# A change to a kernel

A Trainium2 kernel in raw Bass. Each change is traced through the code before it is run; then its result is given, and at the end why.

## The inputs

From the reference program:

~~~python
D_MODEL = 1024
BATCH = 1
SEQ = 512
DEPTH = 2
PLE_DIM = 256
HEAD_DIM = 64
SB_WIDTH = D_MODEL // 4
SB_HEADS = SB_WIDTH // HEAD_DIM
MLA_WIDTH = D_MODEL // 2
MLA_HEADS = MLA_WIDTH // HEAD_DIM
MLA_NOPE_DIM = 64
MLA_ROPE_DIM = 32
MLA_V_DIM = HEAD_DIM
MLA_Q_RANK = 384
MLA_KV_RANK = 256
CONV_WIDTH = D_MODEL // 4
CONV_K = 3
MIX_WIDTH = SB_WIDTH + MLA_WIDTH + CONV_WIDTH
IN_SIZES = (SB_WIDTH, SB_WIDTH, SB_WIDTH,
            MLA_Q_RANK, MLA_KV_RANK, MLA_ROPE_DIM,
            CONV_WIDTH, CONV_WIDTH, CONV_WIDTH)
IN_WIDTH = sum(IN_SIZES)
D_FF = 2816
Q_BLOCK = 128
ROPE_BASE = 10000.0
EPS = 1e-6
NEG_INF = -1e30
N_HEADS_A = 12
N_KV_A = 4
IDX_HEADS = 8
IDX_DIM = 64
IDX_ROPE_DIM = 32
TOPK_MAX = 256
DIL_PATTERNS = ((128, 1), (512, 4), (2048, 16))
HEADS_PER_DIL = 4
N_MEM_HEADS = 4
MEM_TOKENS = 256
D_FF_2 = ((8 * D_MODEL // 3 + 255) // 256) * 256
BLK = 128
ROPE_THETA = 10000.0
NEG = -1e30
A_IN = sum(A_SIZES)
B_IN = sum(B_SIZES)
def setup_inputs(seed=0):
    out = dict(first_inputs(seed))
    for name, value in second_inputs(seed + 1).items():
        if name != "x":
            out[name + "_2"] = value
    return out
def setup_inputs(seed=0):
    import zlib
    import numpy as np
    out = dict(_drawn_inputs(seed))
    spreads = {}
    factors = {'g_mla_q': 6.565,
     'g_mla_kv': 4.512,
     'g_ple_pre': 3.488,
     'l0_norm_mix_2': 7.922,
     'l0_norm_mem_2': 8.0,
     'l0_norm_ffn_2': 7.766,
     'l1_norm_mix_2': 8.0,
     'l1_norm_mem_2': 22.373,
     'l1_norm_ffn_2': 21.551}
    for name, (base, spread) in spreads.items():
        noise = np.random.default_rng([zlib.crc32(name.encode()), seed]).standard_normal(out[name].shape)
        drawn = base * np.exp(spread * noise) if base else spread * noise
        out[name] = __import__('jax').numpy.asarray(drawn.astype(out[name].dtype))
    for name, factor in factors.items():
        out[name] = (out[name] * factor).astype(out[name].dtype)
    return out
~~~

## The kernel

This version passes the check below. Parts that the changes do not touch are left out, as marked.

~~~python
from contextlib import ExitStack, contextmanager
import numpy as np
import concourse.bass as bass
from concourse import mybir
P = 128
D, S, DEPTH = 1024, 512, 2
KD = D // P
QB = S // P
PLE = 256
HD = 64
FF = 2816
KF = FF // P
QR, KVR = 384, 256
KQ, KKV = QR // P, KVR // P
MH, NOPE, ROPE = 8, 64, 32
MQ = NOPE + ROPE
SBH = 4
# ... lines 18 to 21 left out
EPS = 1e-6
# ... lines 23 to 29 left out
IN_A, IN_DSA, IN_DIL = 18, 18, 20
# ... lines 31 to 33 left out
V_MQ, V_MKV, V_CONV = 64, 67, 69
NV = V_CONV + 6
W_FFN0, W_MIX1, W_FFN1, W_FINAL, W_MEM0, W_MEM1, W_FIRST = range(0, 56, 8)
W_INV = 56
NW = W_INV + 3
C_ID, C_TRI, C_ONEN, C_PMLA, C_PFULL, C_PIDX = range(0, 6 * P, P)
# ... lines 40 to 45 stand in the diff
TWO_PI = 2.0 * np.pi
PI_A = float(np.float32(6.28125))
PI_B = float(int((TWO_PI - PI_A) * 2 ** 20) / 2 ** 20)
PI_C = float(TWO_PI - PI_A - PI_B)
ROUND = 12582912.0
class Counts:
# ... lines 52 to 60 left out
    def full(self, s, k=1):
        self.items[s.name] = self.items.get(s.name, 0) + k
        return self._value(s) + self.credit.get(s.name, 0)
    def room(self, s, k=1):
        self.items[s.name] = self.items.get(s.name, 0) + k
        return self._value(s)
    def now(self, s):
        return self._value(s) + self.credit.get(s.name, 0)
    @contextmanager
    def loop(self, n):
        self.calls += 1
        key = (str(self.e.engine), self.calls)
        self.e.nop(nofuse=True)
        with self.e.Fori(0, n) as i:
            before = dict(self.items)
            self.loops.append((i, self.trips.get(key, {})))
            yield i
            self.loops.pop()
        per = {s: v - before.get(s, 0) for s, v in self.items.items()}
        self.trips[key] = per
        for s, v in per.items():
            self.items[s] = before.get(s, 0) + n * v
def program(nc, A, trips):
# ... lines 84 to 90 left out
    def sb(name, shape, dt=F32, offset=None):
        n = int(np.prod(shape[1:])) * (2 if dt == BF16 else 4)
        o = region(-(-n // 32) * 32) if offset is None else offset
        return nc.alloc_sbuf_tensor_at(name, list(shape), dt, offset=o)
    KB = 1024
    X = sb("X", [P, KD, S])
    HH = sb("HH", [P, KD, S], F32R)
    HL = sb("HL", [P, KD, S], F32R)
    raw = sb("raw", [P, 2, TILES * P])
    WH = sb("WH", [P, 2, TILES * P], F32R)
    WL = sb("WL", [P, 2, TILES * P], F32R)
    RS = sb("RS", [P, S])
    RY = sb("RY", [P, S])
    YSS = sb("YSS", [P, S])
    XSS = YSS
    SQ = sb("SQ", [P, 2, S])
    T = sb("T", [P, 2, S])
    TLo = region(2 * KB)
    TL = sb("TL", [P, S], offset=TLo)
    Yo = region(16 * KB)
    Y = sb("Y", [P, KD, S], offset=Yo)
    GS, US = Y[:, 0:2], Y[:, 2:4]
    cf = sb("cf", [P, NC_F])
    mb = sb("mb", [P, NM], BF16)
    identb = sb("identb", [P, P], BF16)
    VALL = sb("VALL", [P, DEPTH * NV + NW])
    VL = sb("VL", [P, NV])
    tabM = sb("tabM", [P, 2, S])
    POS2 = sb("POS2", [P, S])
    zero = sb("zero", [P, 1])
    epsc, lnsc = sb("epsc", [P, 1]), sb("lnsc", [P, 1])
    stat = sb("stat", [P, 4, 4])
    top8 = sb("top8", [P, QB, 8])
    WIT = sb("WIT", [P, QB, IDXH])
# ... lines 125 to 127 left out
    PROJ = sb("PROJ", [P, 20, S], offset=ar)
    QM = sb("QM", [P, MH, S], offset=ar + 40 * KB)
    tabF = sb("tabF", [P, 2, S], offset=ar + 40 * KB)
    tabI = sb("tabI", [P, 2, S], offset=ar + 44 * KB)
    score = [sb(f"score{b}", [P, (b + 1) * P], offset=ar + 48 * KB + b * (b + 1) * 256) for b in range(QB)]
    SEL = [sb(f"SEL{b}", [P, (b + 1) * P], BF16, offset=ar + 53 * KB + b * (b + 1) * 128) for b in range(QB)]
    CH = sb("CH", [P, KQ + KKV, S], F32R, offset=ar + 56 * KB)
    CL = sb("CL", [P, KQ + KKV, S], F32R, offset=ar + 66 * KB)
    NH = sb("NH", [P, KD, MEM], F32R, offset=ar + 56 * KB)
# ... lines 137 to 143 stand in the diff
    PRAW = sb("PRAW", [P, 2, S], offset=ar + 48 * KB)
# ... lines 145 to 153 stand in the diff
    MS_Y, MS_X = PD[:, 0], PD[:, 1]
    credit = {}
    def sem(name, start=0):
        credit[name] = start
        return ctx.enter_context(nc.semaphore(name))
    landed = [sem("w_landed0"), sem("w_landed1")]
# ... lines 160 to 166 stand in the diff
    act_step = sem("act_step")
    x_ready = sem("x_ready")
    hh_ready, hl_ready = sem("hh_ready"), sem("hl_ready")
# ... lines 170 to 178 left out
    pj_done = sem("pj_done", 2)
    vt_ready, vt_done = sem("vt_ready"), sem("vt_done", 2)
    z_ready, zl_ready, zsp_ready, e_ready, w_ready = map(sem, ("z_ready", "zl_ready", "zsp_ready", "e_ready", "w_ready"))
    sbo_ready = sem("sbo_ready")
    cv_ready = sem("cv_ready")
# ... lines 184 to 190 stand in the diff
    key_shared = sem("key_shared")
    part_done = sem("part_done")
    lg_ready, lr_ready, lr_used = sem("lg_ready"), sem("lr_ready"), sem("lr_used", 2)
# ... lines 194 to 196 left out
    tab_arg, tab_ok = sem("tab_arg"), sem("tab_ok")
    out_done = sem("out_done")
    ident, tri, onen = cf[:, C_ID:C_ID + P], cf[:, C_TRI:C_TRI + P], cf[:, C_ONEN:C_ONEN + P]
# ... lines 200 to 205 stand in the diff
                n = (b + 1) * P
                q = QM[0:MQ, h, b * P:(b + 1) * P]
                yield h, q, [(PROJ[0:MQ, h, 0:n], mb[:, M_CAUSAL:M_CAUSAL + P], b * P, 0, n)], \
                    [VTM[:, j, h * HD:(h + 1) * HD] for j in range(b + 1)], slice(b * P, (b + 1) * P)
# ... lines 210 to 251 left out
    def row_width(row):
        return max(seg[-2] + seg[-1] for seg in row[2])
    def groups(values):
# ... lines 255 to 270 stand in the diff
            return [([KVM[:, 2 + c, b * P:(b + 1) * P] for b in range(MB)], VMEM[:, :, c * P:(c + 1) * P]) for c in range(2)]
        out = [([PROJ[:, 4 + c, b * P:(b + 1) * P] for b in range(QB)], VT[:, 0, :, c * P:(c + 1) * P]) for c in range(2)]
# ... lines 273 to 278 stand in the diff
    sb_bank = lambda b: (PA, PA, PB, PB)[b][:, b % 2, 0:S - b * P]
    block = ctx.enter_context(nc.Block())
    @block.sync
    def _(sp):
        n = Counts(sp, credit, trips)
        with n.loop(PIECES // 2) as i:
            for j in range(2):
                sp.wait_ge(w_split, n.room(w_split))
                sp.dma_start(raw[:, j], A["w"][bass.ds(2 * i + j, 1)].rearrange("a p n -> p (a n)")).then_inc(landed[j], 16)
        for k in range(KD):
            sp.wait_ge(yb_ready, DEPTH * KD + k + 1)
            sp.dma_start(A["out"][k], Y[:, k]).then_inc(out_done, 16)
        sp.wait_ge(out_done, 16 * KD)
    @block.gpsimd
    def _(pool):
        n = Counts(pool, credit, trips)
        pool.sem_inc(w_split, 2)
        pool.memset(zero[:], 0.0).then_inc(w_hi, 1)
        pool.wait_ge(w_hi, n.full(w_hi))
        pool.sem_inc(xs_used, 2)
# ... lines 299 to 305 left out
        def split_all(pieces, tiles=TILES):
# ... lines 307 to 309 left out
        def first_two_and_squares(tiles=TILES):
# ... lines 311 to 313 left out
        def sum_squares():
            for k in range(KD):
                pool.wait_ge(xs_ready, n.full(xs_ready))
                if k == 0:
                    ins = pool.tensor_tensor(XSS[:], SQ[:, 0], zero[:, 0:1].broadcast_to([P, S]), ALU.subtract)
                else:
                    ins = pool.tensor_tensor(XSS[:], XSS[:], SQ[:, k % 2], ALU.add)
# ... lines 321 to 350 left out
    def _(pe):
        n = Counts(pe, credit, trips)
        pe.sem_inc(piece_used, 2)
        def piece(slot, out, hi, lo, tiles, start=True, stop=True, cols=(0, P), first_tile=0, done=piece_used):
            for t in range(tiles):
                w = slice((first_tile + t) * P + cols[0], (first_tile + t) * P + cols[1])
                pe.matmul(out, WH[:, slot, w], hi[:, t], start=start and t == 0, stop=False)
                pe.matmul(out, WL[:, slot, w], hi[:, t], start=False, stop=False)
                mm = pe.matmul(out, WH[:, slot, w], lo[:, t], start=False, stop=stop and t == tiles - 1)
            if done is not None:
                mm.then_inc(done, 1)
        def first_pair(out0, out1):
            pe.wait_ge(w_split, n.full(w_split, 2))
            for k in range(KD):
# ... lines 365 to 367 left out
                for slot, out in enumerate((out0, out1)):
                    pe.matmul(out, WH[:, slot, w], HH[:, k], start=a, stop=False)
                    pe.matmul(out, WL[:, slot, w], HH[:, k], start=False, stop=False)
                    mm = pe.matmul(out, WH[:, slot, w], HL[:, k], start=False, stop=z)
# ... lines 372 to 407 left out
        def squares(k, width=S, out=MS_X):
            for i in range(k):
                pe.wait_ge(sq_ready, n.full(sq_ready))
                pe.matmul(out[:, 0:width], onen, SQ[:, i % 2, 0:width],
                          start=i == 0, stop=i == k - 1).then_inc(sq_used, 1)
        def project(pieces, rest=0):
            def pair(reused):
                for j in range(2):
                    if reused:
                        pe.wait_ge(pj_done, n.room(pj_done))
                    pe.wait_ge(w_split, n.full(w_split))
# ... lines 419 to 425 left out
        def to_tokens(which):
            pe.wait_ge(pj_done, n.now(pj_done))
            pe.wait_ge(rot_done, n.now(rot_done))
            pe.wait_ge(pt_done, n.now(pt_done))
            for v, (src, dst) in enumerate(v_list(which)):
                pe.wait_ge(vt_done, n.room(vt_done))
                bank = PC[:, v % 2]
# ... lines 433 to 445 stand in the diff
                pe.wait_ge(zsp_ready, n.full(zsp_ready))
                for k in range(b, QB):
                    o = sb_bank(b)[:, (k - b) * P:]
                    mm = pe.matmul(o, tri if k == b else onen, SBL[:, sb_at(k):sb_at(k) + sb_w(k)], start=False,
                                   stop=k == QB - 1, skip_group_check=True)
                mm.then_inc(e_ready, 1)
            def pv(h):
                pe.wait_ge(w_ready, w_base + QB * (h + 1))
                for b in range(QB):
                    o = PD[64 * (h % 2):64 * (h % 2) + 64, h // 2, b * P:S]
# ... lines 456 to 482 stand in the diff
            for v, (src, rows, tab, perm) in enumerate(rope_list(which)):
                pe.wait_ge(rot_done, n.room(rot_done))
                j = v % 2
                pe.matmul(PC[0:rows, j], cf[0:rows, perm:perm + rows], src[0:rows], start=True, stop=True).then_inc(rot_ready, 1)
        def attend(which):
            rows = RAN[which]()
            pe.wait_ge(rot_done, n.now(rot_done))
            pe.wait_ge(vt_done, n.now(vt_done))
            pe.wait_ge(ol_ready, n.now(ol_ready))
            exp_base, out_base = n.now(p_exp), n.now(ol_ready)
            turned = 0
            def scores(i):
                h, q, segs, values, cols = rows[i]
# ... lines 496 to 498 left out
                for seg in segs:
                    qa, key, mask, at_mask, at_key, w = (q, *seg) if q is not None else seg
                    mm = pe.matmul(bank[:, at_key:at_key + w], qa, key, start=at_key % S == 0, stop=mask is None, skip_group_check=True)
                    if mask is not None:
                        mm = pe.matmul(bank[:, at_mask:at_mask + mask.shape[-1]], identb[:], mask, start=False, stop=True,
# ... lines 504 to 514 left out
            def weigh(i):
                nonlocal weighed
                h, q, segs, values, cols = rows[i]
# ... lines 518 to 522 left out
                for b, v in enumerate(values):
                    mm = pe.matmul(o, v, slot(PRT, i, deep)[:, b * P:(b + 1) * P], start=b == 0, stop=b == len(values) - 1,
# ... lines 525 to 537 left out
        def out_projection(normed=True):
            pe.wait_ge(ol_ready, n.now(ol_ready))
            pe.wait_ge(pt_done, n.now(pt_done))
            with n.loop(KD // 2):
                for j in range(2):
                    output_room(normed)
                    pe.wait_ge(w_split, n.full(w_split))
# ... lines 545 to 547 left out
        def memory_heads():
            squares(KD, MEM, out=PB[:, 0])
            pe.wait_ge(ch_ready, n.full(ch_ready, KD))
            pe.wait_ge(cl_ready, n.full(cl_ready, KD))
            for c in range(4):
                pe.wait_ge(pj_done, n.room(pj_done))
# ... lines 554 to 568 stand in the diff
            pe.wait_ge(key_shared, n.full(key_shared))
            attend("mla")
            out_projection()
            ffn()
            n.full(x_ready, 2 * KD)
            pe.wait_ge(p_ready, n.full(p_ready, 2))
            pe.wait_ge(pj_done, n.now(pj_done))
            for m in range(KD):
                pe.wait_ge(pj_done, n.room(pj_done))
                if m % 4 == 0:
                    pe.wait_ge(w_split, n.full(w_split))
                piece(m // 4, PA[:, m % 2], PH, PL, 2, first_tile=2 * (m % 4), done=piece_used if m % 4 == 3 else part_done)
            pe.wait_ge(pj_done, n.now(pj_done))
# ... lines 582 to 585 left out
        for kind in ("dsa", "dil"):
# ... lines 587 to 609 left out
            else:
                pe.wait_ge(ol_ready, n.now(ol_ready))
                pe.wait_ge(pt_done, n.now(pt_done))
                with n.loop(KD // 4):
                    for j in range(4):
                        output_room(False)
                        if j % 2 == 0:
                            pe.wait_ge(w_split, n.full(w_split))
# ... lines 618 to 621 left out
    def _(act):
        n = Counts(act, credit, trips)
        def load(dst, src, s):
# ... lines 625 to 633 stand in the diff
        def tables_for(what):
            act.nop(nofuse=True)
            if what == LOG_EXP:
                act.preload_act_table_set(what)
            else:
                act.preload_act_table(what)
        def rstd(src, out, size, ready, extra=0.0, w=S):
            act.activation(TL[:, 0:w], src[:, 0:w], ACT.Ln, scale=-1.0 / size, bias=epsc[:, 0:1]).then_inc(act_step, 1)
            act.wait_ge(act_step, n.full(act_step))
            act.activation(out[:, 0:w], TL[:, 0:w], ACT.Exp, scale=-0.5, bias=0.0 if not extra else lnsc[:, 0:1]).then_inc(ready, 1)
        def pre_norm(gain, first=False, embedding=False):
            for k in range(KD):
                if not first:
                    act.wait_ge(x_ready, n.full(x_ready))
                if gain is not None:
                    act.activation(HH[:, k], X[:, k], ACT.Copy, scale=gain(k)).then_inc(hh_ready, 1)
                act.wait_ge(xs_used, n.room(xs_used))
                act.activation(SQ[:, k % 2], X[:, k], ACT.Square).then_inc(xs_ready, 1)
            if embedding:
                act.wait_ge(p_in, n.full(p_in, 16))
                act.activation(PH[:], PRAW[:], ACT.Copy).then_inc(p_ready, 1)
            act.wait_ge(xms_ready, n.full(xms_ready))
            rstd(MS_X, RS, D, rs_ready)
        def residual(gain, layer=None):
# ... lines 658 to 663 left out
        def squares(chunks, bank, size, out, extra=0.0, w=S):
            for k, c in enumerate(chunks):
                act.wait_ge(sq_used, n.room(sq_used))
                act.activation(SQ[:, k % 2, 0:w], c, ACT.Square).then_inc(sq_ready, 1)
            act.wait_ge(sq_used, n.now(sq_used))
            rstd(bank, out, size, rc_ready, extra, w)
        def ffn(normed=True):
            tables_for(ACT.Silu)
            with n.loop(KF // 2) as i:
                for j in range(2):
# ... lines 674 to 677 left out
                    act.activation(HIDH[:, bass.ds(2 * i + j, 1)].rearrange("p a n -> p (a n)"), US[:, j], ACT.Copy).then_inc(hidh_ready, 1)
# ... lines 679 to 686 left out
        def output(i, j, src, pieces):
            act.wait_ge(piece_used, n.full(piece_used, pieces))
            act.nop(nofuse=True)
            act.activation(Y[:, bass.ds(2 * i + j, 1)].rearrange("p a n -> p (a n)"), src, ACT.Copy)
            act.wait_ge(yss_step, n.room(yss_step))
            act.activation(SQ[:, j], src, ACT.Square).then_inc(ysq_ready, 1)
        def to_tokens(which):
            for v, (src, dst) in enumerate(v_list(which)):
                act.wait_ge(vt_ready, n.full(vt_ready))
                bank = PC[:, v % 2, 0:len(src) * P].rearrange("p (b c) -> p b c", c=P)
                act.activation(dst, bank, ACT.Copy).then_inc(vt_done, 1)
# ... lines 698 to 705 stand in the diff
                act.wait_ge(act_step, n.full(act_step))
                act.activation(e, e, ACT.Ln, bias=1.0).then_inc(zl_ready, 1)
            def weight(u):
                h, b = SB_UNITS[u]
                act.wait_ge(e_ready, n.full(e_ready))
# ... lines 711 to 721 stand in the diff
        def attend(which):
            rows = RAN[which]()
            used_base, turned = n.now(pv_done), 0
            deep, late = ring(which)
            for i in range(len(rows) + late + 1):
# ... lines 727 to 732 left out
                if 0 <= k < len(rows):
                    if k >= deep:
                        act.wait_ge(pv_done, used_base + k - deep + 1)
                    for g, m in groups(rows[k][3]):
                        act.wait_ge(pt_ready, n.full(pt_ready))
                        act.activation(slot(PRT, k, deep)[:, g * P:(g + m) * P], PC[:, turned % 2, 0:m * P], ACT.Copy).then_inc(pt_done, 1)
                        turned += 1
                if k > 0 and k % 8 == 0:
                    h = rows[k - 1][0]
                    act.wait_ge(pv_done, used_base + k)
                    act.activation(HH[:, O_AT[which] + h // 2], PD[:, (h // 2) % 2], ACT.Copy).then_inc(oh_ready, 1)
            n.full(pv_done, len(rows))
        def table(tab):
# ... lines 746 to 755 stand in the diff
            residual(lambda k: v_col(V_PRE_MIX + k))
# ... lines 757 to 770 stand in the diff
            with n.loop(KD // 2) as i:
                for j in range(2):
                    output(i, j, PC[:, j], 1)
            residual(lambda k: v_col(V_PRE2 + k))
# ... lines 775 to 779 left out
            with n.loop(KD // 2) as i:
                for j in range(2):
                    act.wait_ge(pj_done, n.full(pj_done))
                    act.activation(T[:, j], T[:, j], ACT.Sigmoid).then_inc(sg_ready, 1)
                    act.wait_ge(yb_ready, n.full(yb_ready))
                    act.wait_ge(yss_step, n.room(yss_step))
                    act.nop(nofuse=True)
                    act.activation(SQ[:, j], Y[:, bass.ds(2 * i + j, 1)].rearrange("p a n -> p (a n)"), ACT.Square).then_inc(ysq_ready, 1)
            tables_for(LOG_EXP)
            residual(lambda k: v_col(V_NEXT + k))
        for kind in ("dsa", "dil"):
# ... lines 791 to 816 left out
            act.wait_ge(piece_used, n.full(piece_used, KD if kind == "dsa" else KD // 2))
# ... lines 818 to 821 left out
    def _(dve):
        n = Counts(dve, credit, trips)
        for s in (yss_step, gu_free, pj_done, mla_done, rot_done, lr_used):
            dve.sem_inc(s, credit[s.name])
        dve.sem_inc(sq_used, 2)
        dve.sem_inc(pt_done, 2)
        def step(ins):
            ins.then_inc(dve_step, 1)
            dve.wait_ge(dve_step, n.full(dve_step))
        def low_part(k, gain):
            dve.wait_ge(hh_ready, n.full(hh_ready))
            dve.scalar_tensor_tensor(out=HL[:, k], in0=X[:, k], scalar=gain(k), in1=HH[:, k],
                                     op0=ALU.mult, op1=ALU.subtract).then_inc(hl_ready, 1)
# ... lines 835 to 853 stand in the diff
                    if per[j]:
                        dve.wait_ge(piece_used, n.full(piece_used, per[j]))
                    else:
                        dve.wait_ge(part_done, n.full(part_done))
                    x = X[:, bass.ds(2 * i + j, 1)].rearrange("p a n -> p (a n)")
                    dve.tensor_tensor(x, x, PC[:, j], ALU.add).then_inc(x_ready, 1)
# ... lines 860 to 865 left out
        def add_squares(j):
            dve.wait_ge(ysq_ready, n.full(ysq_ready))
            dve.tensor_tensor(YSS[:], YSS[:], SQ[:, j], ALU.add).then_inc(yss_step, 1)
            dve.wait_ge(yss_step, n.full(yss_step))
        def ffn(normed=True):
            dve.wait_ge(rs_ready, n.full(rs_ready))
            with n.loop(KF // 2) as i:
                for j in range(2):
                    dve.wait_ge(piece_used, n.full(piece_used))
                    dve.tensor_tensor(GS[:, j], PA[:, j], RS[:], ALU.mult).then_inc(gs_ready, 1)
                    dve.wait_ge(piece_used, n.full(piece_used))
                    dve.tensor_tensor(US[:, j], PB[:, j], RS[:], ALU.mult).then_inc(gu_free, 1)
                    dve.wait_ge(gu_free, n.full(gu_free))
                    dve.wait_ge(sg_ready, n.full(sg_ready))
                    dve.tensor_tensor(US[:, j], US[:, j], GS[:, j], ALU.mult).then_inc(hf_ready, 1)
# ... lines 881 to 887 left out
        def outputs():
            clear_sum()
            with n.loop(KD // 2):
                for j in range(2):
                    add_squares(j)
        def evacuate(first, count, scale=1.0):
# ... lines 894 to 899 stand in the diff
                first, count = 2, count - 2
            if count:
# ... lines 902 to 918 stand in the diff
        def low_of(src, c):
            dve.wait_ge(oh_ready, n.full(oh_ready))
# ... lines 921 to 927 stand in the diff
                step(dve.tensor_scalar(y, g, tap(2), None, ALU.mult))
# ... lines 929 to 936 stand in the diff
                j = v % 2
                dve.tensor_tensor(T[0:rows, j], PC[0:rows, j], tab[0:rows, 1], ALU.mult).then_inc(dve_step, 1)
                n.full(dve_step)
# ... lines 940 to 965 stand in the diff
            deep, late = ring(which)
            for i in range(len(rows) + late + 1):
                if i < len(rows):
                    dve.wait_ge(s_ready, n.full(s_ready))
                    dve.tensor_reduce(stat[:, i % deep, 0:1], score_bank(i, deep)[:, 0:row_width(rows[i])], AX.X, ALU.max,
                                      negate=True).then_inc(nm_ready, 1)
                if 1 <= i <= len(rows):
# ... lines 973 to 975 left out
                    dve.tensor_scalar(p, p, st[:, 2:3], None, ALU.mult).then_inc(p_norm, 1)
# ... lines 977 to 979 left out
        def select():
            for i in range((QB - 1) * IDXH):
# ... lines 982 to 984 left out
                if h == 0:
                    ins = dve.tensor_scalar(score[b][:], T[:, i % 2, 0:w], WIT[:, b, h:h + 1], None, ALU.mult)
                else:
                    ins = dve.scalar_tensor_tensor(out=score[b][:], in0=T[:, i % 2, 0:w], scalar=WIT[:, b, h:h + 1],
# ... lines 989 to 995 left out
            for turn_ in range(TOPK // 8):
                for b in range(1, QB):
                    dve.max(top8[:, b], score[b][:]).then_inc(dve_step, 1)
                dve.wait_ge(dve_step, n.full(dve_step, QB - 1))
                for b in range(1, QB):
                    dve.match_replace(score[b][:], top8[:, b], score[b][:], TAKEN).then_inc(dve_step, 1)
                dve.wait_ge(dve_step, n.full(dve_step, QB - 1))
            for b in range(1, QB):
                dve.tensor_scalar(SEL[b][:], score[b][:], TAKEN / 2, NEG, ALU.is_gt, ALU.mult).then_inc(sel_ready, 1)
        def table(pos, inv, tab):
            x, y = T[:, 0], T[:, 1]
            for t, (quarter, shift) in enumerate(((0.25, np.pi / 2), (0.0, 0.0))):
                step(dve.tensor_scalar(x, pos[:], w_col(W_INV + inv), None, ALU.mult))
                step(dve.tensor_scalar(y, x, 1.0 / TWO_PI, quarter, ALU.mult, ALU.add))
                step(dve.tensor_scalar(y, y, ROUND, None, ALU.add))
                step(dve.tensor_scalar(y, y, ROUND, None, ALU.subtract))
                for part in (PI_A, PI_B, PI_C):
                    step(dve.scalar_tensor_tensor(out=x, in0=y, scalar=-part, in1=x, op0=ALU.mult, op1=ALU.add))
# ... lines 1014 to 1031 stand in the diff
            dve.tensor_scalar(VL[:, 0:16], VALL[:, bass.ds(layer * NV, 16)], 0.5, None, ALU.mult)
            dve.tensor_scalar(VL[:, 16:], VALL[:, bass.ds(layer * NV + 16, NV - 16)], 1.0, None, ALU.mult).then_inc(vec_ok, 1)
            dve.wait_ge(vec_ok, n.full(vec_ok))
# ... lines 1035 to 1045 stand in the diff
            n.full(piece_used, KD)
            outputs()
            residual(V_POST_MIX, lambda k: v_col(V_PRE2 + k))
            ffn()
            residual(V_POST2, lambda k: v_col(V_PRE_PLE + k))
# ... lines 1051 to 1053 left out
            for m in range(KD):
                done = piece_used if m % 4 == 3 else part_done
                dve.wait_ge(done, n.full(done))
                dve.tensor_copy(PROJ[:, m], PA[:, m % 2]).then_inc(pj_done, 1)
            dve.wait_ge(rs_ready, n.full(rs_ready))
            clear_sum()
            n.full(pj_done, KD)
            def gated(j, src, y, proj):
                dve.wait_ge(piece_used, n.full(piece_used))
                dve.tensor_tensor(T[:, j], src, RS[:], ALU.mult).then_inc(pj_done, 1)
                dve.wait_ge(sg_ready, n.full(sg_ready))
                dve.tensor_tensor(y, T[:, j], proj, ALU.mult).then_inc(yb_ready, 1)
                add_squares(j)
            for j in range(2):
                gated(j, PB[:, j], Y[:, j], PROJ[:, j])
            with n.loop(KD // 2 - 1) as i:
                for j in range(2):
                    m = bass.ds(2 * i + (2 + j), 1)
                    gated(j, PA[:, j], Y[:, m].rearrange("p a n -> p (a n)"), PROJ[:, m].rearrange("p a n -> p (a n)"))
            residual(V_POST_PLE, lambda k: v_col(V_NEXT + k))
        for kind in ("dsa", "dil"):
# ... lines 1075 to 1082 left out
            for k in range(KD):
                dve.wait_ge(ch_ready, n.full(ch_ready))
# ... lines 1085 to 1103 left out
def constants():
    cf = np.zeros((P, NC_F), np.float32)
# ... lines 1106 to 1126 left out
def tiles(w, m, width=P):
    return w[:, m * P:m * P + width].reshape(-1, P, width).transpose(1, 0, 2)
def weight_stream(a):
    out = np.zeros((PIECES, P, TILES, P), np.float32)
    at = 0
    def put(*parts):
        nonlocal at
        t = 0
        for w in parts:
            out[at, :, t:t + w.shape[1], :w.shape[2]] = w
            t += w.shape[1]
        at += 1
    def ffn(gate, up, down):
        for m in range(KF):
            put(tiles(gate, m))
            put(tiles(up, m))
        for m in range(KD):
            t = tiles(down, m)
            for q in range(3):
                put(t[:, 8 * q:8 * q + DOWN[q]])
# ... lines 1147 to 1158 stand in the diff
        t[:, :, NOPE:MQ] = tiles(w[:, kv:], 0, ROPE)
        put(t)
        uq, ukv = a["w_mla_uq"][l], a["w_mla_ukv"][l]
        for h in range(MH):
# ... lines 1163 to 1173 left out
    cols = np.concatenate([np.arange(h * HD, (h + 1) * HD) for h in order])
# ... lines 1175 to 1202 left out
def vectors(a, inv):
    cols = lambda g: np.asarray(g).reshape(-1, P).T
# ... lines 1205 to 1213 left out
def lay_out(a):
    chunks = lambda x: np.ascontiguousarray(x.T.reshape(-1, P, x.shape[0]).transpose(1, 0, 2))
    cf, inv, masks = constants()
# ... lines 1217 to 1221 left out
def build(nc, arrays, trips):
    A = {k: nc.dram_tensor(f"in_{k}", v.shape, mybir.dt.from_np(v.dtype), kind="ExternalInput").ap() for k, v in arrays.items()}
    A["out"] = nc.dram_tensor("out_0", (KD, P, S), F32, kind="ExternalOutput").ap()
# ... lines 1225 to 1236 left out
~~~

## The check

Each version is built for the chip and then run in the instruction-level simulator with its race detector on. The run must end, and the outputs must be finite and agree with the reference within bounds. A version can fail by a data race, a semaphore race, a deadlock, NaN or inf, wrong values, a read of memory that it has not written, or a refusal by the build. The simulator fills memory that was never written with NaN and refuses most reads of bytes that still belong to an earlier tile.

## Change 1, to the kernel above

~~~diff
--- before.py
+++ after.py
@@ -40,6 +40,7 @@
 NC_F = 6 * P
 M_CAUSAL, M_STRICT, M_DIL16, M_BAND = 0, P, 2 * P, 3 * P
 NM = 3 * P + QB * S
+X_LOADS = KD + 2
 F32, F32R, BF16, I32 = mybir.dt.float32, mybir.dt.float32r, mybir.dt.bfloat16, mybir.dt.int32
 ALU, ACT, AX = mybir.AluOpType, mybir.ActivationFunctionType, mybir.AxisListType
 LOG_EXP = "natural_log_exp_and_others"
@@ -137,7 +138,7 @@
     NL = sb("NL", [P, KD, MEM], F32R, offset=ar + 64 * KB)
     KVM = sb("KVM", [P, 4, MEM], offset=ar + 72 * KB)
     VT = sb("VT", [P, 3, QB, 4 * HD], offset=ar + 76 * KB)
-    VTM = VT[:, 0:2].rearrange("p a b c -> p (a b c)").rearrange("p (b c) -> p b c", b=QB)
+    VTM = VT[:, 1:3].rearrange("p a b c -> p (a b c)").rearrange("p (b c) -> p b c", b=QB)
     VMEM = sb("VMEM", [P, MB, 4 * HD], offset=TLo)
     PH = sb("PH", [P, 2, S], F32R, offset=ar + 40 * KB)
     PL = sb("PL", [P, 2, S], F32R, offset=ar + 44 * KB)
@@ -145,9 +146,9 @@
     NRAW = sb("NRAW", [P, KD, MEM], offset=Yo)
     PR = sb("PR", [P, 2, 2 * S], offset=Yo)
     PRT = sb("PRT", [P, 2, 2 * S], offset=Yo + 8 * KB)
-    SBE = sb("SBE", [P, 2, S], offset=Yo)
-    SBL = sb("SBL", [P, 10 * P], offset=Yo + 4 * KB)
-    SBW = sb("SBW", [P, 10 * P], offset=Yo + 9 * KB)
+    SBE = sb("SBE", [P, 3, S], offset=Yo)
+    SBL = sb("SBL", [P, 10 * P], offset=Yo + 6 * KB)
+    SBW = sb("SBW", [P, 10 * P], offset=Yo + 11 * KB)
     MRAW = sb("MRAW", [P, NM], offset=ar)
     POSI = sb("POSI", [P, 2, S], I32, offset=ar + 20 * KB)
     PA, PB, PC, PD = (ctx.enter_context(nc.psum_tensor(f"ps{x}", [P, 2, S], F32)) for x in "ABCD")
@@ -160,7 +161,7 @@
     w_hi = sem("w_hi")
     w_split = sem("w_split", 2)
     piece_used = sem("piece_used", 2)
-    consts_in = sem("consts_in")
+    x_in, consts_in = sem("x_in"), sem("consts_in")
     consts_ok = sem("consts_ok")
     vec_ok = sem("vec_ok")
     dve_step = sem("dve_step")
@@ -184,7 +185,7 @@
     oh_ready, ol_ready = sem("oh_ready"), sem("ol_ready")
     ch_ready, cl_ready = sem("ch_ready"), sem("cl_ready")
     rc_ready = sem("rc_ready")
-    mla_done = sem("mla_done", 2)
+    mla_done = sem("mla_done", 1)
     rot_ready, rot_done = sem("rot_ready"), sem("rot_done", 2)
     s_ready, nm_ready, p_exp, p_norm, pt_ready, pv_done = map(sem, ("s_ready", "nm_ready", "p_exp", "p_norm", "pt_ready", "pv_done"))
     pt_done = sem("pt_done", 2)
@@ -200,6 +201,7 @@
     W_AT = DEPTH * NV
     w_col = lambda c: VALL[:, W_AT + c:W_AT + c + 1]
     v_col = lambda c: VL[:, c:c + 1]
+    C_CONV, C_SQ, C_SK, C_SV, C_CQ, C_KR = 0, 8, 10, 12, 14, 19
     def mla_rows():
         for h in range(MH):
             for b in range(QB):
@@ -255,16 +257,16 @@
         return [(g, min(4, len(values) - g)) for g in range(0, len(values), 4)]
     def rope_list(which):
         if which == "mla":
-            return [(PROJ[:, 17], P, tabM, C_PMLA)] + [(QM[:, h], MQ, tabM, C_PMLA) for h in range(MH)]
+            return [(PROJ[:, C_KR], P, tabM, C_PMLA)] + [(QM[:, h], MQ, tabM, C_PMLA) for h in range(MH)]
         if which == "dsa":
             return [(PROJ[:, c], P, tabI, C_PIDX) for c in range(10, 15)] + \
                 [(PROJ[:, c], P, tabF, C_PFULL) for c in range(8)]
         return [(PROJ[:, 6 * g + c], P, tabF, C_PFULL) for g in range(3) for c in range(4)]
     def v_list(which):
         if which == "sb":
-            return [([PROJ[:, 4 + c, b * P:(b + 1) * P] for b in range(QB)], VT[:, 0, :, c * P:(c + 1) * P]) for c in range(2)]
+            return [([PROJ[:, C_SV + c, b * P:(b + 1) * P] for b in range(QB)], VT[:, 0, :, c * P:(c + 1) * P]) for c in range(2)]
         if which == "mla":
-            return [([PROJ[:, 8 + c, b * P:(b + 1) * P] for b in range(QB)], VTM[:, :, c * P:(c + 1) * P]) for c in range(4)]
+            return [([PROJ[:, C_SV + c, b * P:(b + 1) * P] for b in range(QB)], VTM[:, :, c * P:(c + 1) * P]) for c in range(4)]
         if which == "dsa":
             return [([PROJ[:, 8 + c, b * P:(b + 1) * P] for b in range(QB)], VT[:, 0, :, c * P:(c + 1) * P]) for c in range(2)]
         if which == "mem":
@@ -273,6 +275,7 @@
         for g in (1, 2):
             out += [([PROJ[:, 6 * g + 4 + c, b::QB] for b in range(QB)], VT[:, g, :, c * P:(c + 1) * P]) for c in range(2)]
         return out
+    LATE = 2
     SB_UNITS = [(h, b) for h in range(SBH) for b in reversed(range(QB))]
     sb_w = lambda b: S - b * P
     sb_at = lambda b: sum(S - x * P for x in range(b))
@@ -433,13 +436,16 @@
                 for b, s in enumerate(src):
                     t = pe.transpose(bank[:, b * P:(b + 1) * P], s, ident)
                 t.then_inc(vt_ready, 1)
-        def stick_breaking():
+        def latent_norm():
+            squares(KQ, out=PB[:, 0])
+            squares(KKV, out=PB[:, 1])
+        def stick_breaking_and_latent_heads():
             def z(u):
                 h, b = SB_UNITS[u]
                 r = slice(64 * (h % 2), 64 * (h % 2) + 64)
                 if u >= QB:
                     pe.wait_ge(w_ready, w_base + u - QB + 1)
-                pe.matmul(sb_bank(b), PROJ[r, 2 + h // 2, b * P:(b + 1) * P], PROJ[r, h // 2, b * P:S], start=True, stop=False)
+                pe.matmul(sb_bank(b), PROJ[r, C_SK + h // 2, b * P:(b + 1) * P], PROJ[r, C_SQ + h // 2, b * P:S], start=True, stop=False)
                 pe.matmul(sb_bank(b)[:, 0:P], identb[:], mb[:, M_STRICT:M_STRICT + P], start=False, stop=True).then_inc(z_ready, 1)
             def r(u):
                 h, b = SB_UNITS[u]
@@ -456,27 +462,28 @@
                     mm = pe.matmul(o, VT[:, 0, b, h * HD:(h + 1) * HD], SBW[:, sb_at(b):sb_at(b) + sb_w(b)],
                                    start=b == 0, stop=b == QB - 1, skip_group_check=True)
                 mm.then_inc(sbo_ready, 1)
+            def latent_head(m):
+                if m == 0:
+                    pe.wait_ge(ch_ready, n.full(ch_ready, KQ + KKV))
+                    pe.wait_ge(cl_ready, n.full(cl_ready, KQ + KKV))
+                pe.wait_ge(mla_done, n.room(mla_done))
+                pe.wait_ge(w_split, n.full(w_split))
+                piece(m % 2, PC[0:MQ, 0], CH, CL, KQ, cols=(0, MQ), done=None)
+                piece(m % 2, PC[:, 1], CH[:, KQ:], CL[:, KQ:], KKV, first_tile=KQ)
             w_base = n.now(w_ready)
+            pe.wait_ge(rc_ready, n.full(rc_ready, 2))
             pe.wait_ge(vt_done, n.now(vt_done))
-            for u in range(len(SB_UNITS) + 1):
+            for u in range(len(SB_UNITS) + LATE):
                 if u < len(SB_UNITS):
                     z(u)
-                if u > 0:
-                    r(u - 1)
-                    if u % QB == 0:
-                        pv(u // QB - 1)
+                if u >= LATE:
+                    r(u - LATE)
+                if u % 2 == 1 and u // 2 < MH:
+                    latent_head(u // 2)
+                if u >= LATE + 1 and (u - LATE) % QB == 0:
+                    pv((u - LATE) // QB - 1)
+            pv(SBH - 1)
             n.full(w_ready, len(SB_UNITS))
-        def mla_heads():
-            squares(KQ, out=PB[:, 0])
-            squares(KKV, out=PB[:, 1])
-            pe.wait_ge(ch_ready, n.full(ch_ready, KQ + KKV))
-            pe.wait_ge(cl_ready, n.full(cl_ready, KQ + KKV))
-            with n.loop(MH // 2):
-                for j in range(2):
-                    pe.wait_ge(mla_done, n.room(mla_done))
-                    pe.wait_ge(w_split, n.full(w_split))
-                    piece(j, PA[0:MQ, j], CH, CL, KQ, cols=(0, MQ), done=None)
-                    piece(j, PC[:, j], CH[:, KQ:], CL[:, KQ:], KKV, first_tile=KQ)
         def turn(which):
             pe.wait_ge(vt_done, n.now(vt_done))
             pe.wait_ge(pt_done, n.now(pt_done))
@@ -554,15 +561,15 @@
                 pe.wait_ge(w_split, n.full(w_split))
                 piece(c % 2, PA[:, c % 2, 0:MEM], NH, NL, KD)
             to_tokens("mem")
-        pe.wait_ge(consts_ok, 1)
+        pe.wait_ge(x_in, 16 * X_LOADS)
         with n.loop(DEPTH):
             ffn()
             n.full(x_ready, KD)
             project(IN_A)
             to_tokens("sb")
-            stick_breaking()
+            latent_norm()
+            stick_breaking_and_latent_heads()
             n.full(ol_ready, 4)
-            mla_heads()
             pe.wait_ge(mla_done, n.now(mla_done))
             turn("mla")
             to_tokens("mla")
@@ -625,9 +632,10 @@
             act.dma_start(dst, src).then_inc(s, 16)
         act.sem_inc(ysq_ready, 2)
         act.sem_inc(vt_done, 2)
-        load(X[:], A["x"], consts_in)
-        load(VALL[:], A["vec"], consts_in)
-        load(cf[:], A["cf"], consts_in)
+        for k in range(KD):
+            load(X[:, k], A["x"][:, k], x_in)
+        load(VALL[:], A["vec"], x_in)
+        load(cf[:], A["cf"], x_in)
         load(MRAW[:], A["mask"], consts_in)
         load(POSI[:, 0], A["pos"], consts_in)
         load(POSI[:, 1], A["pos2"], consts_in)
@@ -698,8 +706,10 @@
         def stick_breaking():
             def log1p(u):
                 h, b = SB_UNITS[u]
-                e = SBE[:, u % 2, 0:sb_w(b)]
+                e = SBE[:, u % 3, 0:sb_w(b)]
                 act.wait_ge(z_ready, n.full(z_ready))
+                if u >= 3:
+                    act.wait_ge(zsp_ready, sp_base + u - 2)
                 act.activation(e, sb_bank(b), ACT.Abs).then_inc(act_step, 1)
                 act.wait_ge(act_step, n.full(act_step))
                 act.activation(e, e, ACT.Exp, scale=-1.0).then_inc(act_step, 1)
@@ -711,11 +721,13 @@
                 if u >= QB and u % QB == 0:
                     act.wait_ge(sbo_ready, n.full(sbo_ready))
                 act.activation(SBW[:, sb_at(b):sb_at(b) + sb_w(b)], sb_bank(b), ACT.Exp).then_inc(w_ready, 1)
-            for u in range(len(SB_UNITS) + 1):
+            sp_base = n.now(zsp_ready)
+            for u in range(len(SB_UNITS) + LATE):
                 if u < len(SB_UNITS):
                     log1p(u)
-                if u > 0:
-                    weight(u - 1)
+                if u >= LATE:
+                    weight(u - LATE)
+            n.full(zsp_ready, len(SB_UNITS))
             act.wait_ge(sbo_ready, n.full(sbo_ready))
             for c in range(2):
                 act.activation(HH[:, c], PD[:, c], ACT.Copy).then_inc(oh_ready, 1)
@@ -746,10 +758,10 @@
             for t in range(2):
                 act.wait_ge(tab_arg, n.full(tab_arg))
                 act.activation(tab[:, t], tab[:, t], ACT.Sin).then_inc(tab_ok, 1)
+        act.wait_ge(x_in, 16 * X_LOADS)
         act.wait_ge(consts_ok, 1)
+        pre_norm(lambda k: w_col(W_FIRST + k), first=True)
         table(tabM)
-        tables_for(LOG_EXP)
-        pre_norm(lambda k: w_col(W_FIRST + k), first=True)
         with n.loop(DEPTH) as layer:
             act.wait_ge(vec_ok, n.full(vec_ok))
             ffn()
@@ -757,14 +769,14 @@
             n.full(piece_used, IN_A)
             act.wait_ge(pj_done, n.full(pj_done, IN_A))
             to_tokens("sb")
-            stick_breaking()
+            squares([PROJ[:, C_CQ + c] for c in range(KQ)], PB[:, 0], QR, RY, extra=1.0)
+            squares([PROJ[:, C_CQ + KQ + c] for c in range(KKV)], PB[:, 1], KVR, YSS)
+            for c in range(KQ + KKV):
+                act.activation(CH[:, c], PROJ[:, C_CQ + c], ACT.Copy, scale=v_col(V_MQ + c)).then_inc(ch_ready, 1)
             for c in range(2):
                 act.wait_ge(cv_ready, n.full(cv_ready))
                 act.activation(HH[:, 6 + c], T[:, c], ACT.Copy).then_inc(oh_ready, 1)
-            squares([PROJ[:, 12 + c] for c in range(KQ)], PB[:, 0], QR, RY, extra=1.0)
-            squares([PROJ[:, 15 + c] for c in range(KKV)], PB[:, 1], KVR, YSS)
-            for c in range(KQ + KKV):
-                act.activation(CH[:, c], PROJ[:, 12 + c], ACT.Copy, scale=v_col(V_MQ + c)).then_inc(ch_ready, 1)
+            stick_breaking()
             n.full(piece_used, MH)
             to_tokens("mla")
             attend("mla")
@@ -835,19 +847,19 @@
             n.full(hl_ready)
         def residual(post, gain):
             dve.wait_ge(ry_ready, n.full(ry_ready))
-            for k in range(KD + 2):
+            for k in range(KD + 1):
                 if k < KD:
                     if k >= 2:
-                        dve.wait_ge(x_ready, n.now(x_ready))
+                        dve.wait_ge(x_ready, n.now(x_ready) - 1)
                     dve.scalar_tensor_tensor(out=T[:, k % 2], in0=Y[:, k], scalar=v_col(post + k), in1=RY[:],
                                              op0=ALU.mult, op1=ALU.mult).then_inc(dve_step, 1)
                     n.full(dve_step)
-                if 1 <= k <= KD:
-                    dve.wait_ge(dve_step, n.now(dve_step) - (1 if k < KD else 0))
-                    dve.tensor_tensor(X[:, k - 1], X[:, k - 1], T[:, (k - 1) % 2], ALU.add).then_inc(x_ready, 1)
+                if k > 0:
+                    low_part(k - 1, gain)
+                if k < KD:
+                    dve.wait_ge(dve_step, n.now(dve_step))
+                    dve.tensor_tensor(X[:, k], X[:, k], T[:, k % 2], ALU.add).then_inc(x_ready, 1)
                     n.full(x_ready)
-                if k > 1:
-                    low_part(k - 2, gain)
         def plain_residual(per, gain):
             with n.loop(KD // 2) as i:
                 for j in range(2):
@@ -894,6 +906,7 @@
             def chunk(j, out, src):
                 dve.wait_ge(piece_used, n.full(piece_used))
                 dve.scalar_tensor_tensor(out=out, in0=src, scalar=scale, in1=RS[:], op0=ALU.mult, op1=ALU.mult).then_inc(pj_done, 1)
+                n.full(pj_done)
             if first == 0:
                 for j in range(2):
                     chunk(j, PROJ[:, j], PB[:, j])
@@ -902,17 +915,26 @@
                 with n.loop(count // 2) as i:
                     for j in range(2):
                         chunk(j, PROJ[:, bass.ds(2 * i + (first + j), 1)].rearrange("p a n -> p (a n)"), PA[:, j])
-        def stick_breaking():
+        def stick_breaking_and_latent_heads():
             def softplus(u):
                 h, b = SB_UNITS[u]
                 dve.wait_ge(zl_ready, n.full(zl_ready))
                 if u >= QB and u % QB == 0:
                     dve.wait_ge(e_ready, e_base + u)
                 dve.scalar_tensor_tensor(out=SBL[:, sb_at(b):sb_at(b) + sb_w(b)], in0=sb_bank(b), scalar=0.0,
-                                         in1=SBE[:, u % 2, 0:sb_w(b)], op0=ALU.max, op1=ALU.add).then_inc(zsp_ready, 1)
+                                         in1=SBE[:, u % 3, 0:sb_w(b)], op0=ALU.max, op1=ALU.add).then_inc(zsp_ready, 1)
+            def latent_head(m):
+                dve.wait_ge(piece_used, n.full(piece_used))
+                dve.tensor_tensor(QM[0:MQ, m], PC[0:MQ, 0], RY[0:MQ], ALU.mult)
+                dve.tensor_tensor(PROJ[0:NOPE, m], PC[0:NOPE, 1], YSS[0:NOPE], ALU.mult)
+                dve.tensor_tensor(PROJ[64 * (m % 2):64 * (m % 2) + HD, C_SV + m // 2], PC[NOPE:P, 1], YSS[NOPE:P],
+                                  ALU.mult).then_inc(mla_done, 1)
+                n.full(mla_done)
             e_base = n.now(e_ready)
             for u in range(len(SB_UNITS)):
                 softplus(u)
+                if u % 2 == 1:
+                    latent_head(u // 2)
             n.full(e_ready, len(SB_UNITS))
             for c in range(2):
                 low_of(PD[:, c], c)
@@ -921,7 +943,8 @@
             dve.tensor_tensor(HL[:, c], src, HH[:, c], ALU.subtract).then_inc(ol_ready, 1)
         def convolution():
             for c in range(2):
-                b, g, h = PROJ[:, 6 + c], PROJ[:, 8 + c], PROJ[:, 10 + c]
+                b, g, h = PROJ[:, C_CONV + c], PROJ[:, C_CONV + 2 + c], PROJ[:, C_CONV + 4 + c]
+                dve.wait_ge(pj_done, n.now(pj_done))
                 y = T[:, c]
                 tap = lambda k: v_col(V_CONV + 2 * k + c)
                 step(dve.tensor_tensor(g, g, h, ALU.mult))
@@ -929,8 +952,6 @@
                 step(dve.scalar_tensor_tensor(out=y[:, 1:], in0=g[:, :S - 1], scalar=tap(1), in1=y[:, 1:], op0=ALU.mult, op1=ALU.add))
                 step(dve.scalar_tensor_tensor(out=y[:, 2:], in0=g[:, :S - 2], scalar=tap(0), in1=y[:, 2:], op0=ALU.mult, op1=ALU.add))
                 dve.tensor_tensor(y, y, b, ALU.mult).then_inc(cv_ready, 1)
-            for c in range(2):
-                low_of(T[:, c], 6 + c)
         def turn(which):
             for v, (src, rows, tab, perm) in enumerate(rope_list(which)):
                 dve.wait_ge(rot_ready, n.full(rot_ready))
@@ -940,26 +961,19 @@
                 step(dve.tensor_tensor(src[0:rows], src[0:rows], tab[0:rows, 0], ALU.mult))
                 dve.tensor_tensor(src[0:rows], src[0:rows], T[0:rows, j], ALU.add).then_inc(rot_done, 1)
                 n.full(rot_done)
-        def mla_heads():
+        def latent_norm():
             dve.wait_ge(rc_ready, n.full(rc_ready, 2))
             for c in range(KQ + KKV):
                 dve.wait_ge(ch_ready, n.full(ch_ready))
-                dve.scalar_tensor_tensor(out=CL[:, c], in0=PROJ[:, 12 + c], scalar=v_col(V_MQ + c), in1=CH[:, c],
+                dve.scalar_tensor_tensor(out=CL[:, c], in0=PROJ[:, C_CQ + c], scalar=v_col(V_MQ + c), in1=CH[:, c],
                                          op0=ALU.mult, op1=ALU.subtract).then_inc(cl_ready, 1)
-            with n.loop(MH // 2) as i:
-                for j in range(2):
-                    dve.wait_ge(piece_used, n.full(piece_used))
-                    m = bass.ds(2 * i + j, 1)
-                    one = lambda t, r, mm: t[r, mm].rearrange("p a n -> p (a n)")
-                    dve.tensor_tensor(one(QM, slice(0, MQ), m), PA[0:MQ, j], RY[0:MQ], ALU.mult)
-                    dve.tensor_tensor(one(PROJ, slice(0, NOPE), m), PC[0:NOPE, j], YSS[0:NOPE], ALU.mult)
-                    dve.tensor_tensor(one(PROJ, slice(64 * j, 64 * j + HD), bass.ds(i + 8, 1)), PC[NOPE:P, j], YSS[NOPE:P], ALU.mult).then_inc(mla_done, 1)
-            n.full(mla_done, MH)
+            for c in range(2):
+                low_of(T[:, c], 6 + c)
         def share_key():
             dve.wait_ge(rot_done, n.now(rot_done))
             dve.wait_ge(mla_done, n.now(mla_done))
             for h in range(MH):
-                ins = dve.tensor_copy(PROJ[NOPE:MQ, h], PROJ[NOPE:MQ, 17])
+                ins = dve.tensor_copy(PROJ[NOPE:MQ, h], PROJ[NOPE:MQ, C_KR])
             ins.then_inc(key_shared, 1)
         def attend(which):
             rows = RAN[which]()
@@ -1014,18 +1028,19 @@
                 step(dve.tensor_scalar(x, x, float(shift), 3.14159250, ALU.add, ALU.min))
                 dve.tensor_scalar(tab[:, t], x, -3.14159250, None, ALU.max).then_inc(tab_arg, 1)
                 dve.wait_ge(tab_arg, n.full(tab_arg))
-        dve.wait_ge(consts_in, 16 * 6)
-        for ins in (dve.memset(epsc[:], EPS), dve.memset(lnsc[:], float(np.log(MQ ** -0.5))),
+        dve.memset(epsc[:], EPS).then_inc(consts_ok, 1)
+        dve.wait_ge(x_in, 16 * X_LOADS)
+        for k in range(KD):
+            low_part(k, lambda k: w_col(W_FIRST + k))
+        dve.wait_ge(consts_in, 16 * 3)
+        for ins in (dve.memset(lnsc[:], float(np.log(MQ ** -0.5))),
                     dve.tensor_copy(mb[:], MRAW[:]), dve.tensor_copy(identb[:], ident),
                     dve.tensor_copy(POS2[:], POSI[:, 1]), dve.tensor_copy(RY[:], POSI[:, 0])):
             ins.then_inc(dve_step, 1)
             n.full(dve_step)
         dve.wait_ge(dve_step, n.now(dve_step))
-        dve.sem_inc(consts_ok, 1)
         table(RY, 0, tabM)
         dve.wait_ge(tab_ok, n.full(tab_ok, 2))
-        for k in range(KD):
-            low_part(k, lambda k: w_col(W_FIRST + k))
         with n.loop(DEPTH) as layer:
             dve.wait_ge(hl_ready, n.now(hl_ready))
             dve.nop(nofuse=True)
@@ -1035,11 +1050,12 @@
             ffn()
             residual(V_POST1, lambda k: v_col(V_PRE_MIX + k))
             dve.wait_ge(rs_ready, n.full(rs_ready))
-            evacuate(0, 2, HD ** -0.5)
-            evacuate(2, IN_A - 2)
-            stick_breaking()
+            evacuate(C_CONV, 6)
             convolution()
-            mla_heads()
+            evacuate(C_SQ, 2, HD ** -0.5)
+            evacuate(C_SK, IN_A - 8)
+            latent_norm()
+            stick_breaking_and_latent_heads()
             turn("mla")
             share_key()
             attend("mla")
@@ -1147,12 +1163,12 @@
     for l in range(DEPTH):
         ffn(a["w1_gate"][l], a["w1_up"][l], a["w1_down"][l])
         w = a["w_in"][l]
-        for m in (0, 1, 2, 3, 4, 5):
-            put(tiles(w, m))
         kv = 768 + QR + KVR
         cv = kv + ROPE
         for m in range(6):
             put(tiles(w[:, cv:], m))
+        for m in range(6):
+            put(tiles(w, m))
         for m in range(5):
             put(tiles(w[:, 768:], m))
         t = np.zeros((P, TILES, P), np.float32)
~~~

### Trace

**Step 1. Hunks in order.**
- `X_LOADS = KD + 2` is 10.
- `VTM` moves from `VT[:, 0:2]` to `VT[:, 1:3]`.
- SBE gets 3 slots; SBL moves to Yo+6K and SBW to Yo+11K.
- Semaphore `x_in` is new, and `mla_done` credit goes from 2 to 1.
- PROJ columns are named: conv 0-5, q 8-9, k 10-11, v 12-13, latent 14-18, rope key 19.
- `rope_list` and `v_list` follow those names; `LATE = 2`.
- PE: `latent_norm`, then latent heads interleaved with stick-breaking, in PC banks 0 and 1. The first wait is on `x_in`.
- ACT: X is loaded in 8 pieces, SBE has a `zsp_ready` guard, and `pre_norm` precedes `table`.
- DVE: `residual` runs one stage tighter, `chunk` counts `pj_done`, `convolution` sits between evacuations, latent heads are interleaved, and start-up is reordered.
- The weight stream puts conv first.

**Step 2. Space and shapes.** SBE takes 3·2 KB = 6 KB. SBL and SBW take 10·128·4 = 5 KB each, at 6-11 and 11-16 KB, which exactly fills the 16 KB of Y. VT is 12 KB, so `VT[:, 1:3]` is 8 KB, viewed as [P, 4, 512]. That leaves `VT[:, 0]` to the stick-breaking values.

**Step 3. Start-up.** Are the counts right? Ten DMAs on `x_in` give 160, and three on `consts_in` give 48; each wait asks for its full total. `epsc` is written by `dve.memset(epsc[:], EPS).then_inc(consts_ok, 1)` before ACT's `rstd`. PE no longer waits for `identb` and `mb`. DVE waits `dve_step` on those copies before the layer, and PE reads them only after `pe.wait_ge(pj_done, n.now(pj_done))`, so those reads are ordered. `lnsc` reaches ACT by the same route.

**Step 4. Evacuation.** `evacuate(0, 6)` takes columns 0-1 from PB, then 2-5 from PA. `evacuate(8, 2)` and `evacuate(10, 10)` follow, 18 in all. The stream puts conv 6, q/k/v 6, latent 5 and one key tile, which matches, and the scale falls on q only.

**Step 5. Column overwrite.** `latent_head(m)` writes PROJ 0-7 and 12-15. Columns 12-13 were transposed by PE before the pieces that DVE waits on through `piece_used`. Columns 14-15 were read by ACT before `ch_ready`, which DVE has awaited, and by DVE's own CL pass. Conv columns 0-5 are finished. None of these loses a live value.

**Step 6. Stick-breaking loops.** Is there a cycle?
- PE at u=1: z(1), head 0. At u=2: z(2), r(0). At u=3: z(3), r(1), head 1, which needs `mla_done` from head 0; DVE gives that after softplus(1).
- DVE softplus(4) asks `e_ready >= e_base + 4`. r(3) comes at PE u=5, after z(5), which needs `w_ready` 2, given by ACT's weight(1) at its u=3.
- pv(0) is at u=6 and needs weight(3), done at ACT u=5. ACT's weight(4) then awaits pv(0) through `sbo_ready`.
- pv(1) is at u=10, pv(2) at u=14, and pv(3) after the loop. The heads occupy odd u from 1 to 15, eight of them.

The loop advances. SBE slot u%3 is guarded by `sp_base + u - 2`, which covers softplus(u-3).

**Step 7. Banks.** The latent squares use PB banks 0 and 1; `pe.wait_ge(rc_ready, n.full(rc_ready, 2))` precedes z(0), so ACT has read them. PC was released by `vt_done`. One set of PC banks goes with `mla_done` credit 1.

**Step 8. Residual.** At k=2, `n.now(x_ready) - 1` asks for add 0, the last reader of T[:, 0]. The add of chunk k waits on the full `dve_step`, and `low_part(k - 1)` follows ACT's `hh_ready`. At k=8 only `low_part(7)` is left. The pipeline holds.

**Step 9. Convolution.** It now directly follows `evacuate(C_CONV, 6)`. Formerly stick-breaking lay between, and its `zl_ready` came from ACT after ACT had awaited every `pj_done`. The only cover now is `dve.wait_ge(pj_done, n.now(pj_done))`. Is DVE's count true?

- Layer 0: credit 2 plus 6 counted chunks gives 8, and the real value reaches 8 only when all six chunks are done. That is sound.
- Real increments per layer: 18 chunks, 8 PLE copies (`dve.tensor_copy(PROJ[:, m], PA[:, m % 2]).then_inc(pj_done, 1)`) and 8 in `gated` (`dve.tensor_tensor(T[:, j], src, RS[:], ALU.mult).then_inc(pj_done, 1)`): 34.
- Counted by DVE per layer: 18 through the new `n.full(pj_done)`, and 8 through `n.full(pj_done, KD)`. `gated` has no count for `pj_done`, neither in its body nor in its loop. The printed sum is 26.

The passing DVE code prints no wait on `pj_done`, so the shortfall was harmless there.

**Step 10. Layer 1.** The wait asks 2 + 26 + 6 = 34. The semaphore already holds 2 + 34 = 36 when the layer starts, so it passes with no chunk complete. The first op is `step(dve.tensor_tensor(g, g, h, ALU.mult))` with g = PROJ 2 and h = PROJ 4.

Does another wait cover PROJ 4? The `piece_used` wait for chunk 5 follows PE's two-slot room, which proves chunk 3 complete but not chunk 4. Chunk 4's write is thus unordered with the read of h. The Trainium skill's VectorE page states that the drain does not make a same-engine read-after-write safe and that AWS's compiler treats it as needing a semaphore. It also says one intervening op hid staleness on silicon, but that is not an ordering, and the kernel's own `step` helper waits after each dependent op.

Lines 1051 to 1053 are left out and cannot be checked; the printed lines show 26 against 34.

**Step 11. Remaining places.** T after convolution is read by ACT into HH 6-7 and by `low_of(T[:, c], 6 + c)`, and nothing writes T between. `oh_ready` is consumed in that same order, conv first. HH 6-7 are overwritten only after ACT awaited all 18 `pj_done`. `share_key` counts `mla_done` through the new `n.full(mla_done)`.

**Step 12. Weighing.** Space, columns, start-up and the interleaved loops hold. The one fault is the undercounted `pj_done` in the second layer, which leaves the convolution's read of PROJ 4 unordered with its evacuation on every schedule. The data would probably still be right in order, so the race detector should meet it before any wrong value. The forecast is a data race; the remaining doubt lies in the unprinted lines.

Verdict before the run: it fails with a data race (chance of passing: 21 in 100).

### Result

The version failed with a data race.

~~~text
RaceCondition: Single-core race (core 0)
READ(PROJ_77) without proper synchronization with prior op WRITE(PROJ_77) which is DVE instruction #707, but this READ is only synchronized with DVE instructions through #706.
Prior Instruction I-9118 : DVE TensorScalarPtr out=[dt.float32@PROJ_77_set:R[DVE_tmp_9116][[10240, 128], [1, 512]]] in=[dt.float32@psA_set:[[1024, 128], [1, 512]], 1, dt.float32@RS_55_set:[[512, 128], [1, 512]]] op0=AluOpType.mult reverse0=False op1=AluOpType.mult reverse1=False apply_transpose=False is_tensor_scalar_addr=False is_scalar_tensor_tensor=True is_tensor_tensor_scan=False negate_second_output=False  update:S[pj_done]++1
Current Instruction I-9140 : DVE TensorTensor wait:S[pj_done]>=R[DVE_tmp_9137] out=[dt.float32@PROJ_77_set+1024:[[10240, 128], [1, 512]]] in=[dt.float32@PROJ_77_set+1024:[[10240, 128], [1, 512]], dt.float32@PROJ_77_set+2048:[[10240, 128], [1, 512]]] op=AluOpType.mult  update:S[dve_step]++1
~~~

## Trying a fix

Steps 9 and 10 found this. I-9118 (#707) is chunk 4, read from PA bank 0; I-9140 reads PROJ 2 and 4 (+1024, +2048). Its `pj_done` wait asks 34 where 36 already stood, so only chunk 3 (#706) is covered. DVE must count the eight `gated` increments too.

~~~diff
--- before.py
+++ after.py
@@ -1074,5 +1074,5 @@
             dve.wait_ge(rs_ready, n.full(rs_ready))
             clear_sum()
-            n.full(pj_done, KD)
+            n.full(pj_done, 2 * KD)
             def gated(j, src, y, proj):
                 dve.wait_ge(piece_used, n.full(piece_used))
~~~

With 34 counted per layer, the second layer's convolution waits for 2 + 34 + 6 = 42, which the semaphore reaches only when chunk 5 is complete, so the wait covers all six. The eight increments come in the same layer, so no count exceeds the real value unless a left-out line already counts them, which would deadlock. The first layer ran the same order; a hidden fault in later, partly unprinted layers is the main risk. Chance of passing: 82 in 100.

The patched version passed the check.

The pass confirms the cure: each layer's DVE count now takes in the eight `gated` increments, and the convolution's wait is a real one. Nothing of the change is given up, and the printed lines show no other place to mend. The start-up, residual and interleaving hunks ran only together, so none is proven by itself; the patched version was not run on a chip.

## Why change 1 failed

The rule that decides the case: on VectorE a read after the engine's own write needs a wait that covers the write or an explicit drain between them; the Trainium skill's VectorE page says that the DRAIN after each op does not make it safe. A wait whose target can be met before the write is complete does not order that write. Before the change, stick-breaking stood between these lines, and its `zl_ready` came from ACT after `act.wait_ge(pj_done, n.full(pj_done, IN_A))`. Chip harm is unclear: chunk 5 lies between, and that page measured one intervening op to remove the staleness.

The trace in hindsight. The forecast was right. Steps 9 and 10 decided it, and they hold. Step 10 rested partly on the left-out lines 1051 to 1053; the patched version changes only the count and passes, which bears that reading out. Step 12's remark that the data would probably still be right stays unproved, since the failing run stopped at the race.

To carry over. When a change adds a wait whose target comes from an engine's own running count, recount every increment of that semaphore over a whole loop trip, and test the target in the second trip as well as the first.
